# Hybrid transformer step: gated convolution, two feed-forward layers and causal latent attention

A Trainium2 kernel in Tile, and a series of changes to it. Each change is traced through the code, then its result is given.

The kernel runs a gated convolution and spatial mixing, a feed-forward layer, causal latent attention over 1024 positions with eight cached-page samples beside it, and a second feed-forward layer. Most matrix products run on PE as three float32r products of high and low parts (`mm3`), accumulate in PSUM tiles of tag `mm`, and use `aux` tiles for transposes and row statistics. In the attention each head has three query chunks: `scores` writes softmax pieces into `pr` tiles, and one step later `values` transposes them into `th`/`tl` and multiplies by the `vh`/`vl` tiles of `prep_v`. `weave` draws these generators, the sample generator and `vgen` in the order of `(done + 0.5) / n`, which fixes the code order. Semaphores follow the data, a tile gets its slot at its first write, and a slot comes free after the last reader of its tile.

## The inputs

The reference program's inputs, by name, type and shape:

~~~text
x_prompt: float32 [1, 1024, 1024]
x_sample: float32 [8, 1, 1024]
cache_ckv: float32 [1, 80, 128, 256]
cache_kpe: float32 [1, 80, 128, 64]
page_table: int32 [8, 8]
state_conv: float32 [1, 8, 30, 1024]
norm_mix: float32 [2, 1024]
norm_ffn: float32 [2, 1024]
norm_final: float32 [1024]
w_in_ab: float32 [1, 1024, 4096]
gmlp_ln_g: float32 [1, 1024]
gmlp_ln_b: float32 [1, 1024]
w_spatial: float32 [1, 4, 128, 128]
b_spatial: float32 [1, 4, 128]
conv_w: float32 [1, 31, 1024]
conv_b: float32 [1, 1024]
conv_ln_g: float32 [1, 1024]
conv_ln_b: float32 [1, 1024]
w_out_ab: float32 [1, 2048, 1024]
w_in_c: float32 [1, 1024, 832]
q_norm: float32 [1, 512]
kv_norm: float32 [1, 256]
w_uq: float32 [1, 512, 1536]
w_uk: float32 [1, 256, 8, 128]
w_uv: float32 [1, 256, 8, 128]
w_out_c: float32 [1, 1024, 1024]
w_gate: float32 [2, 1024, 2816]
w_up: float32 [2, 1024, 2816]
w_down: float32 [2, 2816, 1024]
~~~

## The kernel

This version passes the check below. Parts that the changes do not touch are left out, as marked.

~~~python
from contextlib import ExitStack
import numpy as np
import concourse.bass as bass
import concourse.tile as tile
from concourse import mybir
from concourse.masks import make_identity
from concourse._compat import with_exitstack
F32 = mybir.dt.float32
F32R = mybir.dt.float32r
BF16 = mybir.dt.bfloat16
I32 = mybir.dt.int32
AF = mybir.ActivationFunctionType
ALU = mybir.AluOpType
AX = mybir.AxisListType
P = 128
D = 1024
KT = D // P
SEQ = 1024
NB = 8
T = SEQ + NB
CH = [(0, 384), (384, 384), (768, 264)]
FT = 22
GROUPS = [2, 4, 4, 4, 4, 4]
HEADS = 8
TAPS = 31
EPS = 1e-6
NTMP = 7
NMM = 4
NPR = 8
LAT = 3
NORM_ACT = 2
NVB = 10
NTB = 4
SCALE = 192.0 ** -0.5
NEG = -1.0e30
UNITS = []
for _m in range(8):
# ... lines 38 to 43 left out
def _ffn_units(layer):
    j = 0
    for g in GROUPS:
        for i in range(j, j + g):
            UNITS.append(("fg", layer, i))
            UNITS.append(("fu", layer, i))
        if g == 4:
            for q in range(4):
                UNITS.append(("fd", layer, j, g, q))
        else:
            for q in range(2):
                UNITS.append(("fd", layer, j, g, q))
        j += g
_ffn_units(0)
UNITS += [("cq", _m) for _m in range(4)] + [("kpe", 0), ("ckv", 0), ("ckv", 1)]
UNITS += [("uq", _i) for _i in (4, 5, 0, 1, 2, 3)]
UNITS += [("uk", 0), ("uv", 0), ("uk", 1), ("uv", 1)]
UNITS += [("oc", _g, _q) for _g in range(2) for _q in range(4)]
_ffn_units(1)
UIDX = {u: i for i, u in enumerate(UNITS)}
VC = {}
# ... lines 65 to 69 left out
NV = _n
@with_exitstack
def hybrid_step(ctx: ExitStack, tc: tile.TileContext,
# ... lines 73 to 76 left out
    PSUM = bass.MemoryType.PSUM
    ACT, DVE, PE, POOL = nc.scalar, nc.vector, nc.tensor, nc.gpsimd
    const = ctx.enter_context(tc.tile_pool(name="const", bufs=1))
    o_s = const.tile([P, HEADS, NB], F32, name="o_s")
    actp = ctx.enter_context(tc.tile_pool(name="actp", bufs=1))
    wp = ctx.enter_context(tc.tile_pool(name="wp", bufs=1))
    ident = const.tile([P, P], F32, name="ident")
    make_identity(nc, ident)
    ones = const.tile([P, P], F32, name="ones")
    nc.gpsimd.memset(ones, 1.0)
    eps_t = const.tile([P, 1], F32, name="eps_t")
    nc.gpsimd.memset(eps_t, EPS)
    vec = const.tile([P, NV], F32, name="vec")
    nc.gpsimd.dma_start(vec, vecs)
    def col(name, k):
        return vec[:, VC[name] + k: VC[name] + k + 1]
    acts = {}
    def open_act_b():
        acts["pool"] = tc.alloc_tile_pool(name="actb", bufs=1, side="right", reuse_waits="tile")
        acts["hib"] = acts["pool"].tile([P, 4, T], F32R, name="act_hib")
        acts["lob"] = acts["pool"].tile([P, 4, T], F32R, name="act_lob")
    acts["hia"] = actp.tile([P, 4, T], F32R, name="act_hia")
    acts["loa"] = actp.tile([P, 4, T], F32R, name="act_loa")
    open_act_b()
    def ah(k, a, e):
        return acts["hia"][:, k, a:e] if k < 4 else acts["hib"][:, k - 4, a:e]
    def al(k, a, e):
        return acts["loa"][:, k, a:e] if k < 4 else acts["lob"][:, k - 4, a:e]
    WR, WS = 2, 4
    wstate = {"dma": 0, "split": 0}
    wraw, wtiles = {}, {}
    def w_dma():
        i = wstate["dma"]
        if i >= len(UNITS):
            return
        t = wp.tile([P, 1024], F32, tag="wraw", name="wraw", bufs=WR)
        nc.sync.dma_start(t, W[i])
        wraw[i] = t
        wstate["dma"] += 1
    def w_next():
# ... lines 117 to 122 left out
        hi = wp.tile([P, 1024], F32R, tag="whi", name="whi", bufs=WS)
        lo = wp.tile([P, 1024], F32R, tag="wlo", name="wlo", bufs=WS)
# ... lines 125 to 129 left out
    def unit(u):
        i = UIDX[u]
        assert i in wtiles, (u, i, wstate)
        return wtiles[i]
    def unit_done(u):
        del wtiles[UIDX[u]]
        w_next()
# ... lines 137 to 139 left out
    def mm3(ps, wh, wl, ah, al, first, last):
        PE.matmul(ps, wh, ah, start=first, stop=False, skip_group_check=True)
        PE.matmul(ps, wh, al, start=False, stop=False, skip_group_check=True)
        PE.matmul(ps, wl, ah, start=False, stop=last, skip_group_check=True)
    def split(dst_hi, dst_lo, src):
        ACT.copy(dst_hi, src)
        DVE.tensor_tensor(dst_lo, src, dst_hi.bitcast(F32), ALU.subtract)
    def mmtile(shape=None, dt=F32):
        return env.psum.tile(shape or [P, 512], dt, tag="mm", name="mm", bufs=env.nmm)
    def auxtile():
        return env.psum.tile([P, 512], F32, tag="aux", name="aux", bufs=env.naux)
    def tmp():
        return env.tmp.tile([P, 512], F32, tag="t", name="t", bufs=env.ntmp)
    def acctile():
        return env.tmp.tile([P, 384], F32, tag="acc", name="acc", bufs=2)
    def small():
        return env.tmp.tile([P, 4], F32, tag="sm", name="sm", bufs=2)
    def sumsq(srcs, n):
        acc = acctile()
        for i, s in enumerate(srcs):
            if i == 0:
                ACT.activation(acc[:, :n], s, AF.Square)
            else:
                t = tmp()
                ACT.activation(t[:, :n], s, AF.Square)
                DVE.tensor_tensor(acc[:, :n], acc[:, :n], t[:, :n], ALU.add)
        return acc
    def rstd_rows(acc, n, width):
        blocks = [(b, min(P, n - b * P)) for b in range((n + P - 1) // P)]
        pst = auxtile()
        for b, w in blocks:
            PE.matmul(pst[:w, b:b + 1], acc[:, b * P:b * P + w], ones[:, 0:1], start=True, stop=True)
        r = small()
        full = len([1 for b, w in blocks if w == P])
        ACT.activation(r[:, :full], pst[:, :full], AF.Sqrt, bias=eps_t, scale=1.0 / width)
        if full < len(blocks):
            w = blocks[-1][1]
            ACT.activation(r[:w, full:full + 1], pst[:w, full:full + 1], AF.Sqrt, bias=eps_t[:w], scale=1.0 / width)
        DVE.reciprocal(r[:, :full], r[:, :full])
        if full < len(blocks):
            DVE.reciprocal(r[:w, full:full + 1], r[:w, full:full + 1])
        dg = tmp()
        for b, w in blocks:
            DVE.tensor_scalar(dg[:w, b * P:b * P + w], ident[:w, :w], r[:w, b:b + 1], None, ALU.mult)
        prs = auxtile()
        for b, w in blocks:
            PE.matmul(prs[:, b * P:b * P + w], ones[:w, :], dg[:w, b * P:b * P + w], start=True, stop=True)
        return prs
    def rms_to_act(xap, c, gname):
        c0, n = CH[c]
        acc = sumsq([xap(k, c0, n) for k in range(KT)], n)
        prs = rstd_rows(acc, n, D)
        for k in range(KT):
            t = tmp()
            DVE.scalar_tensor_tensor(t[:, :n], xap(k, c0, n), col(gname, k), prs[:, :n], ALU.mult, ALU.mult)
            split(ah(k, c0, c0 + n), al(k, c0, c0 + n), t[:, :n])
    def gemm_act(u, c, ps):
        wh, wl = unit(u)
        c0, n = CH[c]
        for k in range(KT):
            mm3(ps[:, :n], wh[:, k * P:(k + 1) * P], wl[:, k * P:(k + 1) * P],
                ah(k, c0, c0 + n), al(k, c0, c0 + n), k == 0, k == KT - 1)
    def blocks_act(us, evac, chunk_outer, pump=None, after=None):
        if chunk_outer:
            for c in range(3):
                for u in us:
# ... lines 206 to 210 left out
                    if c == 2:
                        unit_done(u)
                if after:
                    after(c)
        else:
            for u in us:
                for c in range(3):
                    ps = mmtile()
                    gemm_act(u, c, ps)
                    evac(u, c, ps)
                    if pump:
                        pump()
                unit_done(u)
    env.nmm, env.naux, env.ntmp = NMM, 8 - NMM, NTMP
    env.psum = ctx.enter_context(tc.tile_pool(name="psum", bufs=1, space=PSUM))
    env.tmp = ctx.enter_context(tc.tile_pool(name="tmp", bufs=1))
    x_spill = tc.dram_tile([KT, P, T], F32, name="x_spill")
    qn_spill = tc.dram_tile([HEADS, P, SEQ], F32, name="qn_spill")
    qp_spill = tc.dram_tile([2, 2, P, T], F32, name="qp_spill")
    xstack = ExitStack()
    xpool = xstack.enter_context(tc.tile_pool(name="xpool", bufs=1, reuse_waits="tile"))
    XT = xpool.tile([P, KT, T], F32, name="XT")
    def xap(k, c0, n):
        return XT[:, k, c0:c0 + n]
# ... lines 235 to 240 left out
    with ExitStack() as ph:
        p1 = ph.enter_context(tc.tile_pool(name="p1", bufs=1, reuse_waits="tile"))
        def cacc():
            return p1.tile([P, SEQ], F32, tag="cacc", name="cacc", bufs=2)
        G = p1.tile([P, KT, 30 + T], F32, name="G")
        cw = p1.tile([P, KT, TAPS], F32, name="cw")
        nc.gpsimd.dma_start(cw, convw.rearrange("p (k t) -> p k t", t=TAPS))
        wsT = p1.tile([P, 4, P], F32, name="wsT")
        nc.gpsimd.dma_start(wsT, wst)
        bsB = p1.tile([P, 4, P], F32, name="bsB")
        nc.gpsimd.dma_start(bsB, bsp.rearrange("o (g i) -> o g i", i=P).broadcast_to([P, 4, P]))
        w00B = p1.tile([NB, 4], F32, name="w00B")
# ... lines 253 to 257 left out
        w8 = p1.tile([NB, 4, NB], F32, name="w8")
        for g in range(4):
            DVE.tensor_scalar(w8[:, g, :], ident[:NB, :NB], w00B[:, g:g + 1], None, ALU.mult)
        conv_ops = []
        def conv_pair(i0):
            accs = [cacc(), cacc()]
            def first(i, a):
                DVE.tensor_scalar(a, G[:, i, 0:SEQ], cw[:, i, 0:1], col("cb", i), ALU.mult, ALU.add)
            def tap(i, a, k):
                out = a if k < TAPS - 1 else G[:, i, 30:30 + SEQ]
                DVE.scalar_tensor_tensor(out, G[:, i, k:k + SEQ], cw[:, i, k:k + 1], a, ALU.mult, ALU.add)
            def tail(i):
                nc.gpsimd.dma_start(o_conv[:, i, :], G[:, i, SEQ:SEQ + 30])
            for j in range(2):
                yield lambda j=j: tail(i0 + j)
            for j in range(2):
                yield lambda j=j: first(i0 + j, accs[j])
            for k in range(1, TAPS):
                for j in range(2):
                    yield lambda j=j, k=k: tap(i0 + j, accs[j], k)
        active = []
        PUMP = [0.0]
        def pump(rate=2.2):
            PUMP[0] += rate
            while PUMP[0] >= 1.0:
                PUMP[0] -= 1.0
                while active:
                    if isinstance(active[0], int):
                        active[0] = conv_pair(active[0])
                    f = next(active[0], None)
                    if f is None:
                        active.pop(0)
                        continue
                    f()
                    break
        def pair(m, c):
            c0, n = CH[c]
            pb, pg = mmtile(), mmtile()
            gemm_act(("zg", m), c, pg)
            sg = tmp()
            ACT.activation(sg[:, :n], pg[:, :n], AF.Sigmoid)
            gemm_act(("zb", m), c, pb)
            DVE.tensor_tensor(G[:, m, 30 + c0:30 + c0 + n], pb[:, :n], sg[:, :n], ALU.mult)
            pump(4.0)
        def pair_done(m):
            unit_done(("zb", m))
            unit_done(("zg", m))
            if m % 2 == 1:
                active.append(m - 1)
# ... lines 307 to 319 left out
        for h in range(4):
# ... lines 321 to 330 left out
            rd = p1.tile([P, 2, NB], F32, tag="rd", name="rd", bufs=1)
# ... lines 332 to 335 left out
        NTOK = 9
        vsum = p1.tile([P, NTOK, 4], F32, name="vsum")
        vss2 = [tmp(), tmp()]
        def vss(a, e):
            return vss2[a // 512][:NB, a % 512:a % 512 + e - a]
        vst = p1.tile([P, 3, NTOK], F32, name="vst")
# ... lines 342 to 364 left out
        vsq = p1.tile([NB, 2], F32, name="vsq")
        for n in range(NTOK):
# ... lines 367 to 369 left out
            jk = env.tmp.tile([P, D], BF16, tag="t", name="t", bufs=env.ntmp)
# ... lines 371 to 397 left out
        def gate(m, c):
# ... lines 399 to 401 left out
            if c == 0:
                Tb = p1.tile([P, P], F32, tag="Tb", name="Tb", bufs=4)
# ... lines 404 to 422 left out
        def evac_u(u, c, ps):
            c0, n = CH[c]
            ut = tmp()
            ACT.activation(ut[:, :n], ps[:, :n], AF.Gelu_apprx_tanh)
            utiles[(u[1], c)] = ut
            pending.append((u[1], c))
            if len(pending) > 2:
                gate(*pending.pop(0))
        pending = []
        def after_u(c):
            while pending:
                gate(*pending.pop(0))
            c0, n = CH[c]
            for m in range(8):
                split(ah(m, c0, c0 + n), al(m, c0, c0 + n), XT[:, m, c0:c0 + n])
                nc.gpsimd.dma_start(XT[:, m, c0:c0 + n], xT[m][:, c0:c0 + n])
# ... lines 439 to 442 left out
        def add_x(m, c, ps):
            c0, n = CH[c]
            DVE.tensor_tensor(XT[:, m, c0:c0 + n], ps[:, :n], XT[:, m, c0:c0 + n], ALU.add)
        blocks_act([("oa", m) for m in range(4)], lambda u, c, ps: add_x(u[1], c, ps), True, pump)
        def after_oa(c):
            if c == 0:
                while active:
                    pump(4.0)
            ln_conv(c)
# ... lines 452 to 473 left out
    def ffn(layer, final):
        with ExitStack() as ph:
            NS = 5
            p2 = ph.enter_context(tc.tile_pool(name="p2", bufs=1, reuse_waits="tile"))
            hid = {}
            def hidden(j, c):
                c0, n = CH[c]
                if j not in hid:
                    hid[j] = (p2.tile([P, T], F32R, tag="hh", name="hh", bufs=NS),
                              p2.tile([P, T], F32R, tag="hl", name="hl", bufs=NS))
                pg, pu = mmtile(), mmtile()
                gemm_act(("fg", layer, j), c, pg)
                sg = tmp()
                ACT.activation(sg[:, :n], pg[:, :n], AF.Silu)
                gemm_act(("fu", layer, j), c, pu)
                DVE.tensor_tensor(sg[:, :n], pu[:, :n], sg[:, :n], ALU.mult)
                split(hid[j][0][:, c0:c0 + n], hid[j][1][:, c0:c0 + n], sg[:, :n])
# ... lines 491 to 509 left out
                def down(u, c):
                    wh, wl = unit(u)
                    c0, n = CH[c]
                    for mi in range(mq):
                        m = u[4] * mq + mi
                        ps = mmtile()
                        for i, j in enumerate(js):
                            o = (i * mq + mi) * P
                            mm3(ps[:, :n], wh[:, o:o + P], wl[:, o:o + P],
                                hid[j][0][:, c0:c0 + n], hid[j][1][:, c0:c0 + n], i == 0, i == len(js) - 1)
                        DVE.tensor_tensor(XT[:, m, c0:c0 + n], ps[:, :n], XT[:, m, c0:c0 + n], ALU.add)
# ... lines 521 to 551 left out
    mp = mstack.enter_context(tc.tile_pool(name="mp", bufs=1, reuse_waits="tile"))
    kv_hi = mp.tile([P, 2, T], F32R, name="kv_hi")
    kv_lo = mp.tile([P, 2, T], F32R, name="kv_lo")
    KD = mp.tile([P, SEQ], F32R, name="KD")
    KL = mp.tile([64, SEQ], F32R, name="KL")
    qs_n = mp.tile([P, HEADS, NB], F32, name="qs_n")
    qs_p = mp.tile([64, HEADS, NB], F32, name="qs_p")
    kvs = mp.tile([P, 2, NB], F32, name="kvs")
    kps = mp.tile([64, NB], F32, name="kps")
    dmask = mp.tile([P, P], F32, name="dmask")
# ... lines 562 to 564 left out
    with ExitStack() as ph:
        pj = ph.enter_context(tc.tile_pool(name="pj", bufs=1, reuse_waits="tile"))
        CZ = {}
        def cz(kind, k):
            if (kind, k) not in CZ:
                CZ[kind, k] = pj.tile([P, T], F32, tag="cz", name="cz", bufs=4)
            return CZ[kind, k]
        cq_hi = pj.tile([P, 4, T], F32R, name="cq_hi")
        cq_lo = pj.tile([P, 4, T], F32R, name="cq_lo")
        def table(i, c):
            c0, n = CH[c]
            t = pj.tile([P, 384], F32, tag="tab", name="tab", bufs=3)
            nc.gpsimd.dma_start(t[:, :n], tabs[i][:, c0:c0 + n])
            return t
# ... lines 579 to 597 left out
        def norm_cq(c):
            c0, n = CH[c]
            srcs = [cz("q", k)[:, c0:c0 + n] for k in range(4)]
            prs = rstd_rows(sumsq(srcs, n), n, 512)
            for k in range(4):
                DVE.scalar_tensor_tensor(srcs[k], srcs[k], col("qn", k), prs[:, :n], ALU.mult, ALU.mult)
                split(cq_hi[:, k, c0:c0 + n], cq_lo[:, k, c0:c0 + n], srcs[k])
        def norm_ckv(c):
            c0, n = CH[c]
            srcs = [cz("k", k)[:, c0:c0 + n] for k in range(2)]
            prs = rstd_rows(sumsq(srcs, n), n, 256)
            for k in range(2):
                DVE.scalar_tensor_tensor(srcs[k], srcs[k], col("kvn", k), prs[:, :n], ALU.mult, ALU.mult)
                split(kv_hi[:, k, c0:c0 + n], kv_lo[:, k, c0:c0 + n], srcs[k])
                nc.gpsimd.dma_start(o_ckv[k][:, c0:c0 + n], srcs[k])
            if c == 2:
                for k in range(2):
                    DVE.tensor_copy(kvs[:, k, :], cz("k", k)[:, SEQ:T])
# ... lines 616 to 659 left out
    with ExitStack() as ph:
        pa = ph.enter_context(tc.tile_pool(name="pa", bufs=1, reuse_waits="tile"))
        pr_ = ph.enter_context(tc.tile_pool(name="par", bufs=1, side="right", reuse_waits="tile"))
        def sample_attention():
            sp = pa
            idx = sp.tile([P, 64], I32, name="idx")
# ... lines 666 to 671 left out
            ql = sp.tile([P, 2, 88], F32, name="ql")
            qp = sp.tile([64, 88], F32, name="qp")
# ... lines 674 to 677 left out
            def gather(table, width, b, pg):
                t = sp.tile([P, width], F32, tag="kt", name="kt", bufs=8)
                nc.gpsimd.indirect_dma_start(
                    out=t, out_offset=None, in_=table,
                    in_offset=bass.IndirectOffsetOnAxis(ap=idx[:, b * 8 + pg:b * 8 + pg + 1], axis=0))
                return t
            def keys(r, pg):
                return [gather(cacheK, 384, 4 * r + jb, pg) for jb in range(4)]
            def latents(r, pg):
                return [gather(cacheN, 256, 4 * r + jb, pg) for jb in range(4)]
            yield
            for g in range(4):
                uk = tmp()
                nc.sync.dma_start(uk, wukT[g])
                for hh in range(2):
                    h = 2 * g + hh
                    for kt in range(2):
                        ps = auxtile()
                        o = hh * 256 + kt * P
                        PE.matmul(ps[:, :NB], uk[:, o:o + P], qs_n[:, h, :], start=True, stop=True)
                        DVE.tensor_copy(qlv[:, kt, :, h], ps[:, :NB])
                if g % 2:
                    yield
            cn8 = sp.tile([NB, 256], F32, name="cn8")
            for kt in range(2):
                ps = auxtile()
                PE.transpose(ps[:NB, :P], kvs[:, kt, :], ident)
                DVE.tensor_copy(cn8[:, kt * P:(kt + 1) * P], ps[:NB, :P])
            olT = sp.tile([P, 2, HEADS, NB], F32, name="olT")
            nxt = keys(0, 0)
            yield
            for r in range(2):
                pr = [tmp(), tmp()]
                for pg in range(8):
                    cur = nxt
                    nxt = keys(r, pg + 1) if pg < 7 else latents(r, 0)
                    s = auxtile()
                    for jb in range(4):
                        b = 4 * r + jb
                        kt_ = cur[jb]
                        o = s[32 * jb:32 * jb + 32, :P]
                        tp = (0, 32 * jb)
                        PE.matmul(o, ql[:, 0, 8 * b:8 * b + 32], kt_[:, 0:P], start=True, stop=False, tile_position=tp)
                        PE.matmul(o, ql[:, 1, 8 * b:8 * b + 32], kt_[:, P:2 * P], start=False, stop=False,
                                  tile_position=tp)
                        PE.matmul(o, qp[:, 8 * b:8 * b + 32], kt_[:64, 2 * P:3 * P], start=False, stop=True,
                                  tile_position=tp)
                    DVE.tensor_copy(pr[pg // 4][:, (pg % 4) * P:(pg % 4 + 1) * P], s[:, :P])
                    yield
                snew = auxtile()
                for jb in range(4):
                    b = 4 * r + jb
                    o = snew[32 * jb:32 * jb + 32, 0:1]
                    tp = (0, 32 * jb)
                    PE.matmul(o, ql[:, 0, 8 * b:8 * b + 32], kvs[:, 0, b:b + 1], start=True, stop=False,
                              tile_position=tp)
                    PE.matmul(o, ql[:, 1, 8 * b:8 * b + 32], kvs[:, 1, b:b + 1], start=False, stop=False,
                              tile_position=tp)
                    PE.matmul(o, qp[:, 8 * b:8 * b + 32], kps[:, b:b + 1], start=False, stop=True, tile_position=tp)
                sn = sp.tile([P, 1], F32, tag="sn", name="sn", bufs=2)
                DVE.tensor_copy(sn, snew[:, 0:1])
                mx = sp.tile([P, 4], F32, tag="smx", name="smx", bufs=2)
                for i in range(2):
                    DVE.tensor_reduce(mx[:, i:i + 1], pr[i], AX.X, ALU.max)
                DVE.tensor_tensor(mx[:, 0:1], mx[:, 0:1], mx[:, 1:2], ALU.max)
                DVE.tensor_tensor(mx[:, 0:1], mx[:, 0:1], sn, ALU.max)
                DVE.tensor_scalar(mx[:, 0:1], mx[:, 0:1], -SCALE, None, ALU.mult)
                for i in range(2):
                    ACT.activation(pr[i], pr[i], AF.Exp, bias=mx[:, 0:1], scale=SCALE, accum_out=mx[:, 2 + i:3 + i])
                ACT.activation(sn, sn, AF.Exp, bias=mx[:, 0:1], scale=SCALE)
                sm = mx[:, 2:3]
                DVE.tensor_tensor(sm, sm, mx[:, 3:4], ALU.add)
                DVE.tensor_tensor(sm, sm, sn, ALU.add)
                DVE.reciprocal(sm, sm)
                for i in range(2):
                    DVE.tensor_scalar(pr[i], pr[i], sm, None, ALU.mult)
                DVE.tensor_scalar(sn, sn, sm, None, ALU.mult)
                yield
                ols = sp.tile([P, 256], F32, tag="ols", name="ols", bufs=1)
                for pg in range(9):
                    ps = auxtile()
                    pq = sp.tile([P, P], F32, tag="pq", name="pq", bufs=1)
                    if pg < 8:
                        cur = nxt
                        nxt = latents(r, pg + 1) if pg < 7 else (keys(r + 1, 0) if r == 0 else None)
                        PE.transpose(ps[:, :P], pr[pg // 4][:, (pg % 4) * P:(pg % 4 + 1) * P], ident)
                        ACT.copy(pq, ps[:, :P])
                    else:
                        cur = []
                        for jb in range(4):
                            t = sp.tile([1, 256], F32, tag="cn", name="cn", bufs=1)
                            nc.gpsimd.dma_start(t, cn8[4 * r + jb:4 * r + jb + 1, :])
                            cur.append(t)
                        PE.transpose(ps[:1, :P], sn, ident)
                        ACT.copy(pq[:1, :], ps[:1, :P])
                    np_ = P if pg < 8 else 1
                    ol = auxtile()
                    for jb in range(4):
                        PE.matmul(ol[32 * jb:32 * jb + 32, :256], pq[:np_, 32 * jb:32 * jb + 32], cur[jb],
                                  start=True, stop=True, tile_position=(0, 32 * jb))
                    if pg == 0:
                        DVE.tensor_copy(ols, ol[:, :256])
                    else:
                        DVE.tensor_tensor(ols, ols, ol[:, :256], ALU.add)
                    yield
                ps = auxtile()
                for kt in range(2):
                    PE.transpose(ps[:, kt * P:(kt + 1) * P], ols[:, kt * P:(kt + 1) * P], ident)
                for kt in range(2):
                    DVE.tensor_copy(
                        olT[:, kt, :, 4 * r:4 * r + 4],
                        ps[:, kt * P:(kt + 1) * P].rearrange("p (b x) -> p x b", x=32)[:, 0:HEADS, :])
                yield
            for g in range(4):
                uv = tmp()
                nc.sync.dma_start(uv, uvraw[g])
                for hh in range(2):
                    h = 2 * g + hh
                    ps = auxtile()
                    for kt in range(2):
                        o = kt * 256 + hh * P
                        PE.matmul(ps[:, :NB], uv[:, o:o + P], olT[:, kt, h, :], start=kt == 0, stop=kt == 1)
                    DVE.tensor_copy(o_s[:, h, :], ps[:, :NB])
                    if h >= 4:
                        split(acts["hia"][:, h - 4, SEQ:T], acts["loa"][:, h - 4, SEQ:T], o_s[:, h, :])
                if g % 2:
                    yield
        sample = sample_attention()
        KQ = {}
        V = {}
        CP = [(0, 384), (384, 384), (768, 256)]
        def prep_v(hp):
            wh, wl = unit(("uv", hp // 2))
            for t_ in range(8):
                ps = mmtile()
                for k in range(2):
                    r = slice(k * 512 + (hp % 2) * 256, k * 512 + (hp % 2) * 256 + 256)
                    kh = kv_hi[:, k, t_ * P:(t_ + 1) * P]
                    kl = kv_lo[:, k, t_ * P:(t_ + 1) * P]
                    PE.matmul(ps[:, :256], kh, wh[:, r], start=k == 0, stop=False, skip_group_check=True)
                    PE.matmul(ps[:, :256], kh, wl[:, r], start=False, stop=False, skip_group_check=True)
                    PE.matmul(ps[:, :256], kl, wh[:, r], start=False, stop=k == 1, skip_group_check=True)
                vh = pr_.tile([P, 256], F32R, tag="vh", name="vh", bufs=NVB)
                vl = pr_.tile([P, 256], F32R, tag="vl", name="vl", bufs=NVB)
                split(vh, vl, ps[:, :256])
                V[(hp, t_)] = (vh, vl)
                yield
        def prep_k(h, half):
            wh, wl = unit(("uk", h // 4))
            c0, n = 512 * half, 512
            ps = mmtile()
            for k in range(2):
                o = k * 512 + (h % 4) * P
                mm3(ps[:, :n], wh[:, o:o + P], wl[:, o:o + P], kv_hi[:, k, c0:c0 + n], kv_lo[:, k, c0:c0 + n],
                    k == 0, k == 1)
            kh = pa.tile([P, 512], F32R, tag="kh", name="kh", bufs=3)
            kl = pa.tile([P, 512], F32R, tag="kl", name="kl", bufs=3)
            split(kh, kl, ps)
            KQ[("k", h, half)] = (kh, kl)
        def prep_q(h, c):
            c0, n = CP[c]
            qr = tmp()
            nc.sync.dma_start(qr[:, :n], qn_spill[h][:, c0:c0 + n])
            qh = pa.tile([P, 384], F32R, tag="qh", name="qh", bufs=3)
            qlo = pa.tile([P, 384], F32R, tag="ql_", name="ql_", bufs=3)
            split(qh[:, :n], qlo[:, :n], qr[:, :n])
            pr = tmp()
            for half in range(2):
                nc.sync.dma_start(pr[64 * half:64 * half + 64, :n],
                                  qp_spill[h // 4][:, 32 * (h % 4):32 * (h % 4) + 32, c0:c0 + n])
            QS = pa.tile([P, 384], F32R, tag="qs", name="qs", bufs=3)
            ACT.copy(QS[:, :n], pr[:, :n])
            DVE.tensor_tensor(QS[64:, :n], pr[64:, :n], QS[64:, :n].bitcast(F32), ALU.subtract)
            KQ[("q", h, c)] = (qh, qlo, QS)
        def scores(h, c, out):
            c0, n = CP[c]
            qh, qlo, QS = KQ.pop(("q", h, c))
            for i in range(c0 // P, (c0 + n) // P):
                nk = (i + 1) * P
                r = slice(i * P - c0, i * P - c0 + P)
                pieces = [(a, min(nk, a + 512)) for a in range(0, nk, 512)]
                st = pa.tile([P, 4], F32, tag="st", name="st", bufs=6)
                pss, prs = [], []
                for pi, (a, e) in enumerate(pieces):
                    kh, kl = KQ[("k", h, pi)]
                    w = e - a
                    s = mmtile()
                    o = s[:, :w]
                    PE.matmul(o, qh[:, r], kh[:, :w], start=True, stop=False, skip_group_check=True)
                    PE.matmul(o, qh[:, r], kl[:, :w], start=False, stop=False, skip_group_check=True)
                    PE.matmul(o, qlo[:, r], kh[:, :w], start=False, stop=False, skip_group_check=True)
                    PE.matmul(o, QS[:, r], KD[:, a:e], start=False, stop=False, skip_group_check=True)
                    PE.matmul(o, QS[:64, r], KL[:, a:e], start=False, stop=True, skip_group_check=True)
                    if e == nk:
                        DVE.tensor_tensor(s[:, w - P:w], s[:, w - P:w], dmask, ALU.add)
                    DVE.tensor_reduce(st[:, pi:pi + 1], o, AX.X, ALU.max)
                    pss.append(o)
                    if e < nk:
                        yield
                if len(pieces) == 2:
                    DVE.tensor_tensor(st[:, 0:1], st[:, 0:1], st[:, 1:2], ALU.max)
                DVE.tensor_scalar(st[:, 0:1], st[:, 0:1], -SCALE, None, ALU.mult)
                for pi, o in enumerate(pss):
                    p = pa.tile([P, 512], F32, tag="pr", name="pr", bufs=NPR)
                    w = pieces[pi][1] - pieces[pi][0]
                    ACT.activation(p[:, :w], o, AF.Exp, bias=st[:, 0:1], scale=SCALE, accum_out=st[:, 2 + pi:3 + pi])
                    prs.append(p)
                if len(pieces) == 2:
                    DVE.tensor_tensor(st[:, 2:3], st[:, 2:3], st[:, 3:4], ALU.add)
                DVE.reciprocal(st[:, 2:3], st[:, 2:3])
                for pi, p in enumerate(prs):
                    w = pieces[pi][1] - pieces[pi][0]
                    if NORM_ACT and pi >= NORM_ACT - 1:
                        ACT.activation(p[:, :w], p[:, :w], AF.Copy, scale=st[:, 2:3])
                    else:
                        DVE.tensor_scalar(p[:, :w], p[:, :w], st[:, 2:3], None, ALU.mult)
                out.append(prs)
                yield
        def values(h, c, prs):
            c0, n = CP[c]
            q0 = c0 // P
            nq = n // P
            nj = (c0 + n) // P
            ops = mmtile()
            tt = {}
            def transposed(j):
                f = max(0, j - q0)
                pt = auxtile()
                for i in range(f, nq):
                    PE.transpose(pt[:, i * P:(i + 1) * P], prs[i][j // 4][:, (j % 4) * P:(j % 4 + 1) * P], ident)
                th = pr_.tile([P, 384], F32R, tag="th", name="th", bufs=NTB)
                tl = pr_.tile([P, 384], F32R, tag="tl", name="tl", bufs=NTB)
                split(th[:, f * P:n], tl[:, f * P:n], pt[:, f * P:n])
                tt[j] = (th, tl, f)
            def product(j):
                th, tl, f = tt.pop(j)
                vh, vl = V[(h // 2, j)]
                vr = slice((h % 2) * P, (h % 2) * P + P)
                o = ops[:, f * P:n]
                PE.matmul(o, vh[:, vr], th[:, f * P:n], start=j == 0, stop=False, skip_group_check=True)
                PE.matmul(o, vh[:, vr], tl[:, f * P:n], start=False, stop=False, skip_group_check=True)
                PE.matmul(o, vl[:, vr], th[:, f * P:n], start=False, stop=j == nj - 1, skip_group_check=True)
            for j in range(nj + LAT):
                if j < nj:
                    transposed(j)
                if j >= LAT:
                    product(j - LAT)
                yield
            split(ah(h % 4, c0, c0 + n), al(h % 4, c0, c0 + n), ops[:, :n])
        def out_proj_half():
            for q in range(4):
                wh, wl = unit(("oc", 0, q))
                for c in range(3):
                    c0, n = CP[c]
                    for mi in range(2):
                        m = 2 * q + mi
                        xr = tmp()
                        nc.sync.dma_start(xr[:, :n], x_spill[m][:, c0:c0 + n])
                        ps = mmtile()
                        for k in range(4):
                            o = k * 256 + mi * P
                            mm3(ps[:, :n], wh[:, o:o + P], wl[:, o:o + P], ah(k, c0, c0 + n), al(k, c0, c0 + n),
                                k == 0, k == 3)
                        DVE.tensor_tensor(xr[:, :n], ps[:, :n], xr[:, :n], ALU.add)
                        nc.gpsimd.dma_start(x_spill[m][:, c0:c0 + n], xr[:, :n])
                unit_done(("oc", 0, q))
        def prep_v_gen(hp):
            for _ in prep_v(hp):
                yield
            if hp % 2:
                unit_done(("uv", hp // 2))
        def weave(gens):
            lists = [(g, n) for g, n in gens if g is not None]
            done = [0] * len(lists)
            live = [True] * len(lists)
            while any(live):
                i = min((k for k in range(len(lists)) if live[k]), key=lambda k: (done[k] + 0.5) / lists[k][1])
                done[i] += 1
                if next(lists[i][0], "end") == "end":
                    live[i] = False
        def samples(n):
            for _ in range(n):
                if next(sample, "end") == "end":
                    return
                yield
        NS_ = {0: 3, 1: 5, 2: 4}
        steps = [(h, c) for h in range(HEADS) for c in range(3)]
        prev = None
        prep_k(0, 0)
        prep_q(0, 0)
        for si, (h, c) in enumerate(steps):
            out = []
            gens = [(scores(h, c, out), NS_[c])]
            if prev is not None:
                gens.append((values(*prev), (3, 6, 8)[prev[1]] + LAT))
            if c == 1 and h % 2 == 0:
                gens.append((vgen, 5))
            if si >= 1:
                gens.append((samples(2), 2))
            weave(gens)
            if prev is not None and prev[:2] == (3, 2):
                out_proj_half()
            if si + 1 < len(steps):
                h1, c1 = steps[si + 1]
                if c1 < 2:
                    prep_k(h1, c1)
                    if c1 == 1 and h1 % 4 == 3:
                        unit_done(("uk", h1 // 4))
                prep_q(h1, c1)
            if c == 0 and h % 2 == 0:
                vgen = prep_v_gen(h // 2)
                for _ in range(3):
                    next(vgen)
            prev = (h, c, out)
        weave([(values(*prev), 10), (samples(100), 20)])
    mstack.close()
    open_act_b()
    xstack = ExitStack()
    xpool = xstack.enter_context(tc.tile_pool(name="xpool", bufs=1, reuse_waits="tile"))
    XT = xpool.tile([P, KT, T], F32, name="XT")
    for c0, n in CH:
# ... lines 999 to 1001 left out
    for c in range(3):
        c0, n = CH[c]
        for q in range(4):
            wh, wl = unit(("oc", 1, q))
            if c == 2:
                raw = wp.tile([P, 1024], F32, tag="wraw", name="wraw", bufs=WR)
                nc.sync.dma_start(raw, W[UIDX[("oc", 0, q)]])
            for mi in range(2):
                m = 2 * q + mi
                ps = mmtile()
                for k in range(4):
                    o = k * 256 + mi * P
                    mm3(ps[:, :n], wh[:, o:o + P], wl[:, o:o + P], ah(k, c0, c0 + n), al(k, c0, c0 + n),
                        k == 0, k == 3 and c < 2)
                if c == 2:
                    for k in range(4):
                        o = k * 256 + mi * P
                        PE.matmul(ps[:, SEQ - c0:n], raw[:, o:o + P], o_s[:, k, :], start=False, stop=k == 3,
                                  skip_group_check=True)
                DVE.tensor_tensor(XT[:, m, c0:c0 + n], ps[:, :n], XT[:, m, c0:c0 + n], ALU.add)
            if c == 2:
                unit_done(("oc", 1, q))
        rms_to_act(xap, c, "nf1")
    ffn(1, True)
    xstack.close()
    acts["pool"].release()
_OUTS = [("y", (KT, P, T)), ("ckv", (2, P, T)), ("kpe", (64, T)), ("conv", (P, KT, 30)),
         ("convs", (P, KT, NB, TAPS)), ("v", (NB, D))]
def _unit_array(u, w):
    def cols(a, c0, n):
        k = a.shape[0] // P
        return a.reshape(k, P, a.shape[1])[:, :, c0:c0 + n].transpose(1, 0, 2).reshape(P, k * n)
# ... lines 1034 to 1079 left out
def _tables():
    half = 32
    inv = np.power(np.float32(10000.0), -np.arange(half, dtype=np.float32) / np.float32(half)).astype(np.float32)
    pos = np.concatenate([np.arange(SEQ), np.full(NB, SEQ)]).astype(np.float32)
    ang = inv[:, None] * pos[None, :]
    c, s = np.cos(ang), np.sin(ang)
    return np.stack([np.concatenate([c, c, -s, s]), np.concatenate([c] * 4), np.concatenate([s] * 4)]).astype(np.float32)
def kernel(**inputs):
# ... lines 1088 to 1095 left out
    def fm(v):
        return v.reshape(-1, P).T
# ... lines 1098 to 1125 left out
    for name, v in ins.items():
        v = np.ascontiguousarray(v)
        arrays[f"in_{name}"] = v
        args.append(nc.dram_tensor(f"in_{name}", v.shape, mybir.dt.from_np(v.dtype), kind="ExternalInput").ap())
    for name, shape in _OUTS:
        args.append(nc.dram_tensor(f"out_{name}", shape, F32, kind="ExternalOutput").ap())
# ... lines 1132 to 1146 left out
~~~

## The check

Each version is built for the chip and then run in the instruction-level simulator with its race detector on. The run must end, and the outputs must be finite and agree with the reference within bounds. A version can fail by a data race (a PSUM bank conflict among them), a semaphore race, a deadlock, NaN or inf, wrong values, a read of memory that it has not written, or a refusal by the build. The simulator fills memory that was never written with NaN and refuses most reads of bytes that still belong to an earlier tile. Tile gives a tile its slot at its first write; tiles of one tag take their slots in the order in which the code first writes them, while other ready work may be reordered; a deadlock over slots is found when the kernel is built.

## Change 1, to the kernel above

~~~diff
--- before.py
+++ after.py
@@ -26,9 +26,8 @@
 EPS = 1e-6
 NTMP = 7
 NMM = 4
-NPR = 8
-LAT = 3
-NORM_ACT = 2
+NPR = 7
+LAT = 2
 NVB = 10
 NTB = 4
 SCALE = 192.0 ** -0.5
@@ -885,13 +884,9 @@
                 if len(pieces) == 2:
                     DVE.tensor_tensor(st[:, 2:3], st[:, 2:3], st[:, 3:4], ALU.add)
                 DVE.reciprocal(st[:, 2:3], st[:, 2:3])
-                for pi, p in enumerate(prs):
-                    w = pieces[pi][1] - pieces[pi][0]
-                    if NORM_ACT and pi >= NORM_ACT - 1:
-                        ACT.activation(p[:, :w], p[:, :w], AF.Copy, scale=st[:, 2:3])
-                    else:
-                        DVE.tensor_scalar(p[:, :w], p[:, :w], st[:, 2:3], None, ALU.mult)
-                out.append(prs)
+                dg = pa.tile([P, P], F32, tag="dg", name="dg", bufs=4)
+                DVE.tensor_scalar(dg, ident, st[:, 2:3], None, ALU.mult)
+                out.append((prs, dg))
                 yield
         def values(h, c, prs):
             c0, n = CP[c]
@@ -904,7 +899,8 @@
                 f = max(0, j - q0)
                 pt = auxtile()
                 for i in range(f, nq):
-                    PE.transpose(pt[:, i * P:(i + 1) * P], prs[i][j // 4][:, (j % 4) * P:(j % 4 + 1) * P], ident)
+                    PE.matmul(pt[:, i * P:(i + 1) * P], prs[i][0][j // 4][:, (j % 4) * P:(j % 4 + 1) * P], prs[i][1],
+                              start=True, stop=True)
                 th = pr_.tile([P, 384], F32R, tag="th", name="th", bufs=NTB)
                 tl = pr_.tile([P, 384], F32R, tag="tl", name="tl", bufs=NTB)
                 split(th[:, f * P:n], tl[:, f * P:n], pt[:, f * P:n])
~~~

The change stops normalising the pr tiles, builds a diagonal dg of reciprocal row sums per query block and multiplies by it in place of the transpose in values, and sets NPR to 7 and LAT to 2. Two things are to be checked: whether each matmul against dg yields the transposed, row-normalised block, and whether seven pr and four dg slots serve scores while values reads the previous step's tiles.

A matmul forms `lhsT.T @ rhs` (the Trainium skill, "TensorE: Matmul & The Clock Gate"). Here `lhsT` is 128 query rows by 128 keys, and `dg` is `ident` with row q scaled by `st[:, 2:3]`. Output column q is therefore row q of the block times its reciprocal sum. Every slice of `pt` is one matmul with `start=True, stop=True`. By the skill's PSUM page a start clears flag bits, not data, so neighbouring slices survive.

The chunks of a head write 3, 5, 4 `pr` and 3, 3, 2 `dg` tiles. In chunk 1 both weights are 5: block 3 makes 4 `pr` and 4 `dg`, then each transposing call retires one of each. In chunk 2 block 6 comes at 0.375, after `transposed(2)`: 5 + 2 = 7 `pr`, 3 + 1 = 4 `dg`. `transposed(3)` to `transposed(5)` retire all older ones before block 7 at 0.875. In chunk 0, 4 + 3 = 7 `pr`; `transposed(7)` at 0.75 precedes the third `dg` at 0.833, peak 4.

One 2048-byte slot leaves `pa` and four of 512 bytes enter.

Verdict: it passes the check.

Result: the version passed the check.

## Change 2, to the kernel above

~~~diff
--- before.py
+++ after.py
@@ -27,8 +27,7 @@
 NTMP = 7
 NMM = 4
 NPR = 8
-LAT = 3
-NORM_ACT = 2
+LAT = 2
 NVB = 10
 NTB = 4
 SCALE = 192.0 ** -0.5
@@ -887,10 +886,7 @@
                 DVE.reciprocal(st[:, 2:3], st[:, 2:3])
                 for pi, p in enumerate(prs):
                     w = pieces[pi][1] - pieces[pi][0]
-                    if NORM_ACT and pi >= NORM_ACT - 1:
-                        ACT.activation(p[:, :w], p[:, :w], AF.Copy, scale=st[:, 2:3])
-                    else:
-                        DVE.tensor_scalar(p[:, :w], p[:, :w], st[:, 2:3], None, ALU.mult)
+                    DVE.tensor_scalar(p[:, :w], p[:, :w], st[:, 2:3], None, ALU.mult)
                 out.append(prs)
                 yield
         def values(h, c, prs):
~~~

The change normalises every piece of the probabilities with DVE.tensor_scalar, drops NORM_ACT and lowers LAT from 3 to 2. Two things are to be checked: whether each new pr tile in scores can obtain one of its NPR slots under the weave's new order, and whether product(j) still finds the th and tl tiles of transposed(j) intact at the shorter distance.

The three chunks of a head write 3, 5 and 4 `pr` tiles. The sums 3 + 5 = 8 and 4 + 3 = 7 fit in NPR = 8 whatever the order; only chunk 2, with 5 + 4 = 9, needs turnover. There `values` weighs 6 + 2 = 8 and is drawn at 0.0625, 0.1875 and so on, while `scores` weighs 4 and is drawn at 0.125, 0.375, 0.625, 0.875.

Block 6 writes its two tiles at 0.375, so 7 are held. `transposed(3)` at 0.4375 is the last reader of the three first pieces, and `transposed(4)` and `transposed(5)` end by 0.6875. Block 7 writes at 0.875, so every new tile finds a slot. The `DVE.tensor_scalar` line covers the same `p[:, :w]` before `out.append(prs)`.

Call j of `values` writes `th` and `tl` for j and then runs `product(j - LAT)`. With LAT = 2 the tiles j - 2, j - 1 and j are live together, three of NTB = 4. `range(nj + LAT)` runs every product once, and no slot passes on before its product has read it.

Verdict: it passes the check.

Result: the version passed the check.

## Change 3, on top of change 2

~~~diff
--- before.py
+++ after.py
@@ -27,7 +27,8 @@
 NTMP = 7
 NMM = 4
 NPR = 8
-LAT = 2
+LAT = 3
+NORM_ACT = 2
 NVB = 10
 NTB = 4
 SCALE = 192.0 ** -0.5
@@ -877,7 +878,7 @@
                     DVE.tensor_tensor(st[:, 0:1], st[:, 0:1], st[:, 1:2], ALU.max)
                 DVE.tensor_scalar(st[:, 0:1], st[:, 0:1], -SCALE, None, ALU.mult)
                 for pi, o in enumerate(pss):
-                    p = pa.tile([P, 512], F32, tag="pr", name="pr", bufs=NPR)
+                    p = pa.tile([P, 512], F32, tag="pr", name="pr", bufs=8)
                     w = pieces[pi][1] - pieces[pi][0]
                     ACT.activation(p[:, :w], o, AF.Exp, bias=st[:, 0:1], scale=SCALE, accum_out=st[:, 2 + pi:3 + pi])
                     prs.append(p)
@@ -888,7 +889,7 @@
                     w = pieces[pi][1] - pieces[pi][0]
                     DVE.tensor_scalar(p[:, :w], p[:, :w], st[:, 2:3], None, ALU.mult)
                 out.append(prs)
-                yield
+            return out
         def values(h, c, prs):
             c0, n = CP[c]
             q0 = c0 // P
~~~

The change sets LAT to 3, defines an unread NORM_ACT, writes the pr count as 8, and replaces the yield after each query block in scores by a return of out. Two things are to be checked: whether the list out that values receives is complete when it is read, and whether the eight pr slots suffice when scores advances in longer runs between values' transposes.

`return out` stands at the indentation of `for i in range(c0 // P, (c0 + n) // P):`, so it runs after the last block, when each block has reached `out.append(prs)`. In `weave` the call `next(lists[i][0], "end")` turns the generator's end into "end", and the loop lasts until no generator is live. `prev = (h, c, out)` follows `weave(gens)`, and `values(*prev)` is drawn in a later weave. The list is complete when it is read.

Chunk 0 now runs in one draw, but its 3 `pr` tiles beside the 4 of the previous chunk make 7. Chunk 1 makes 3 + 5 = 8. Chunk 2 would make 9: `scores` is drawn at 0.125, 0.375 and 0.625, and `values`, of weight 9, at (j + 0.5) / 9.

Block 6 writes its tiles at 0.375 with 5 older ones held, 7 in all. `transposed(3)`, `transposed(4)` and `transposed(5)` come at 0.389, 0.5 and 0.611, so all 5 older tiles are free when block 7 writes at 0.625. Eight slots suffice. LAT = 3 keeps four `th` tiles live, equal to NTB.

Verdict: it passes the check.

Result: the version passed the check.

## Change 4, to the kernel above

~~~diff
--- before.py
+++ after.py
@@ -872,8 +872,6 @@
                         DVE.tensor_tensor(s[:, w - P:w], s[:, w - P:w], dmask, ALU.add)
                     DVE.tensor_reduce(st[:, pi:pi + 1], o, AX.X, ALU.max)
                     pss.append(o)
-                    if e < nk:
-                        yield
                 if len(pieces) == 2:
                     DVE.tensor_tensor(st[:, 0:1], st[:, 0:1], st[:, 1:2], ALU.max)
                 DVE.tensor_scalar(st[:, 0:1], st[:, 0:1], -SCALE, None, ALU.mult)
~~~

The change removes the yield between the two pieces of a query block in scores, leaving one yield per block, and keeps the NS_ weights. Two things are to be checked: whether the mm slots hold both pieces' s tiles beside ops and the tiles of vgen, and whether every pr tile can obtain a slot in the order that weave now produces.

A two-piece block now writes both `s` tiles, and `AF.Exp` reads both, before its one yield. `prep_v` splits each `ps` before yielding, and `values` keeps one `ops`. Two `s`, one `ops` and one `ps` make 4, which is NMM, so each `mm` tile finds a slot in code order.

The chunks write 3, 5 and 4 `pr` tiles; 3 + 5 = 8 and 4 + 3 = 7 fit in eight slots. In chunk 2 `scores` is drawn at 0.125 and 0.375 and `values`, weight 9, at 0.056, 0.167, 0.278, 0.389. Block 6 raises the count from 5 to 7, and block 7's first piece takes the eighth slot. Its second `Exp` must wait for a tile that `transposed(3)` reads last, and that call stands later in the code.

The three transposes of `transposed(3)` need only finished `pr` tiles, `ident` and an `aux` slot. `scores` takes no `aux` tile, and `transposed(0)` to `transposed(2)` fill three of four `th` slots. The transposes are ready work, run past the waiting `Exp`, and free three slots. The wait runs one way and closes no circle.

Verdict: it passes the check.

Result: the version passed the check.

## Change 5, on top of change 2

~~~diff
--- before.py
+++ after.py
@@ -27,7 +27,7 @@
 NTMP = 7
 NMM = 4
 NPR = 8
-LAT = 2
+LAT = 3
 NVB = 10
 NTB = 4
 SCALE = 192.0 ** -0.5
@@ -871,8 +871,6 @@
                         DVE.tensor_tensor(s[:, w - P:w], s[:, w - P:w], dmask, ALU.add)
                     DVE.tensor_reduce(st[:, pi:pi + 1], o, AX.X, ALU.max)
                     pss.append(o)
-                    if e < nk:
-                        yield
                 if len(pieces) == 2:
                     DVE.tensor_tensor(st[:, 0:1], st[:, 0:1], st[:, 1:2], ALU.max)
                 DVE.tensor_scalar(st[:, 0:1], st[:, 0:1], -SCALE, None, ALU.mult)
~~~

The change raises LAT from 2 to 3 and removes the yield between the two pieces of a query block in scores. Two things are to be checked: whether the NTB slots of th and tl cover all the tiles that are live before product(j - LAT) reads the oldest, and whether the NPR slots of pr turn over in the order that weave now produces.

Call j of `values` first writes `th` and `tl` for j and then runs `product(j - LAT)`. With LAT = 3 the tiles j - 3, j - 2, j - 1 and j are live when the new one is written, and `product(j - 4)` belongs to the call before. Four tiles meet NTB = 4, and the last three calls of `range(nj + LAT)` drain the rest before the next chunk's `values` starts.

`pr` tiles number 3, 5 and 4 per chunk, so only chunk 2 passes eight, with 5 + 4 = 9. `scores` is drawn there at 0.125 and 0.375, one block each, and `transposed(3)` comes at 3.5 / 9 = 0.389. At 0.375 block 6 and block 7's first piece have filled the eight slots, and block 7's second `Exp` waits.

What frees a slot is `transposed(3)`, the last reader of three first-piece tiles. Its transposes write a `pt` of tag `aux`, which `scores` never uses, and read tiles finished one step earlier. Nothing they need hangs on the waiting `Exp`, so they are scheduled ahead of it and the ninth tile gets its slot.

Verdict: it passes the check.

Result: the version passed the check.

## Change 6, on top of change 5

~~~diff
--- before.py
+++ after.py
@@ -871,6 +871,8 @@
                         DVE.tensor_tensor(s[:, w - P:w], s[:, w - P:w], dmask, ALU.add)
                     DVE.tensor_reduce(st[:, pi:pi + 1], o, AX.X, ALU.max)
                     pss.append(o)
+                    if e < nk:
+                        yield
                 if len(pieces) == 2:
                     DVE.tensor_tensor(st[:, 0:1], st[:, 0:1], st[:, 1:2], ALU.max)
                 DVE.tensor_scalar(st[:, 0:1], st[:, 0:1], -SCALE, None, ALU.mult)
~~~

The change restores the yield after the first piece of a two-piece query block in scores, with LAT at 3. Two things are to be checked: whether the s tile held in mm across that yield leaves slots for the work woven in before its Exp, and whether scores' pr tiles can obtain slots while values still reads the previous step's.

Across the restored yield `scores` keeps the first piece's `s`, since its `AF.Exp` comes after the second piece. The work drawn meanwhile holds one `ops`; `vgen` splits its `ps` before it yields; the sample generator uses `auxtile()`. When the second `s` is written, two `s` and `ops` make 3. When `vgen` writes, one `s`, `ops` and `ps` make 3. Four `mm` slots cover both.

A head's chunks write 3, 5 and 4 `pr` tiles. Chunk 1 beside chunk 0 makes 8, chunk 0 beside chunk 2 makes 7, both within NPR = 8. Chunk 2 beside chunk 1 would make 9.

There the four draws of `scores` fall at 0.125, 0.375, 0.625 and 0.875, and `values`, of weight 9, is drawn at (j + 0.5) / 9. Block 6 adds two tiles at 0.375, which makes 7. `transposed(3)` at 0.389 frees three, and `transposed(4)` and `transposed(5)`, at 0.5 and 0.611, free the other two. Block 7 writes at 0.875 beside block 6's pair alone, so 4 are held.

Verdict: it passes the check.

Result: the version passed the check.

## Change 7, on top of change 1

~~~diff
--- before.py
+++ after.py
@@ -966,8 +966,8 @@
             gens = [(scores(h, c, out), NS_[c])]
             if prev is not None:
                 gens.append((values(*prev), (3, 6, 8)[prev[1]] + LAT))
-            if c == 1 and h % 2 == 0:
-                gens.append((vgen, 5))
+            if c == 0 and h % 2 == 0:
+                weave([(prep_v_gen(h // 2), 8)])
             if si >= 1:
                 gens.append((samples(2), 2))
             weave(gens)
@@ -980,10 +980,6 @@
                     if c1 == 1 and h1 % 4 == 3:
                         unit_done(("uk", h1 // 4))
                 prep_q(h1, c1)
-            if c == 0 and h % 2 == 0:
-                vgen = prep_v_gen(h // 2)
-                for _ in range(3):
-                    next(vgen)
             prev = (h, c, out)
         weave([(values(*prev), 10), (samples(100), 20)])
     mstack.close()
~~~

The change runs prep_v_gen to its end before the weave of each even head's first step, instead of starting it after that weave and finishing it in the next. Two things are to be checked: whether the V tiles and the uv unit are ready when values and prep_v read them, and whether prep_v's mm, vh and vl tiles obtain slots while values(*prev) has yet to read the previous pair's V.

At h = 0 the inner `weave` fills `V[(0, 0)]` to `V[(0, 7)]`, eight of NVB = 10 slots, before step (0, 0), and `values` of that step is drawn one step later. `unit(("uv", 0))` serves pairs 0 and 1, and its `unit_done` runs only for odd `hp`. Entries and unit are ready in time.

At h = 2 the inner `weave` runs while `prev` is (1, 2). That `values` has nj = 8 and still has to read all eight tiles of pair 0, in products that stand later in the code. Two new `vh` tiles take slots 9 and 10, and the third waits for a pair 0 tile to be read out.

The `ps` tiles of `t_` = 2 to 5 wait for their splits and hold all four `mm` slots, so `t_` = 6 waits for one. `ops` has the same tag and is first written by `product(0)`, behind `t_` = 6 and 7. Without `ops` no product reads pair 0, no `vh` slot comes free, and the `ps` tiles stay: the circle is closed.

Verdict: it deadlocks.

Result: the version deadlocked.

~~~text
DeadlockException: Deadlock detected!
Tile whi_14845 (needed by I-14847, InstTensorCopy from kernel.py::124) is waiting for a slot of tag 'whi' (without tag= or offset=, a tile's tag is its name) of pool 'wp' (bufs=4); all of that tag's slots are held by whi_13321, whi_13425, whi_13529, whi_13633.
Tile wraw_14849 (needed by I-14850, InstDMACopy from kernel.py::112) is waiting for a slot of tag 'wraw' (without tag= or offset=, a tile's tag is its name) of pool 'wp' (bufs=2); all of that tag's slots are held by wraw_13533, wraw_13637.
Tile cn_15917 (needed by I-15918, InstDMACopy from kernel.py::768) is waiting for a slot of tag 'cn' (without tag= or offset=, a tile's tag is its name) of pool 'pa' (bufs=1); all of that tag's slots are held by cn_15915.
[cut]
~~~
